# A change to a kernel

A Trainium2 kernel in raw Bass. Each change is traced through the code before it is run; then its result is given, and at the end why.

## The inputs

From the reference program:

~~~python
D_MODEL = 1024
BATCH = 1
SEQ = 128
DEPTH = 2
DEC_BATCH = 1
DEC_SEQ = 512
PAST_LEN = 128
GRID_W = 64
N_ATT_LAYERS = (DEPTH + 1) // 2
N_SSD_LAYERS = DEPTH // 2
EPS = 1e-6
MIX_W = D_MODEL
DA_HEADS = 4
DA_HD = 64
DA_QK_W = DA_HEADS * 2 * DA_HD
DA_V_W = DA_HEADS * 2 * DA_HD
POOL_W = MIX_W - DA_V_W
POOL_WINDOWS = (2, 4, 8, 16)
POOL_GROUPS = 4
POOL_GC = POOL_W // POOL_GROUPS
ATT_IN_W = 2 * DA_QK_W + DA_V_W + POOL_W
Q_BLOCK = 128
ROPE_THETA = 10000.0
ROPE_NF = DA_HD // 4
SSD_DI = 2 * D_MODEL
SSD_HEADDIM = 64
SSD_HEADS = SSD_DI // SSD_HEADDIM
SSD_GROUPS = 4
SSD_STATE = 128
SSD_CONV = 3
SSD_CHUNK = 128
SSD_XBC_W = SSD_DI + 2 * SSD_GROUPS * SSD_STATE
SSD_IN_W = SSD_DI + SSD_XBC_W + 2 * SSD_HEADS
D_FF = 2816
FFN_CONV = 3
kernel_name = "hybrid_diffusion_diffattn_pool_ssd_step"
~~~

The reference program's inputs, by name, type and shape:

~~~text
x_prompt: float32 [1, 128, 1024]
x_sample: float32 [1, 512, 1024]
cache_k: float32 [1, 1, 128, 4, 2, 64]
cache_v: float32 [1, 1, 128, 4, 128]
state_ssm_fwd: float32 [1, 1, 32, 64, 128]
state_ssm_bwd: float32 [1, 1, 32, 64, 128]
c: float32 [1, 1024]
c_ctx: float32 [1024]
ada_w: float32 [2, 1024, 6144]
ada_b: float32 [2, 6144]
norm_mix_g: float32 [2, 1024]
norm_ffn_g: float32 [2, 1024]
att_w_in: float32 [1, 1024, 2048]
att_lambda: float32 [1, 4, 64]
att_subln_g: float32 [1, 128]
pool_w: float32 [1, 4, 128, 128]
pool_scale: float32 [1, 512]
att_w_out: float32 [1, 1024, 1024]
ssd_w_in: float32 [1, 1024, 5184]
ssd_conv_w: float32 [1, 3, 3072]
ssd_conv_b: float32 [1, 3072]
ssd_dt_bias: float32 [1, 2, 32]
ssd_a_log: float32 [1, 2, 32]
ssd_d: float32 [1, 32]
ssd_norm_g: float32 [1, 2048]
ssd_w_out: float32 [1, 2048, 1024]
ffn_w_up: float32 [2, 1024, 5632]
ffn_conv_w: float32 [2, 3, 5632]
ffn_conv_b: float32 [2, 5632]
ffn_w_down: float32 [2, 2816, 1024]
final_norm_g: float32 [1024]
~~~

## The kernel

This version passes the check below. Parts that the changes do not touch are left out, as marked.

~~~python
import math
from contextlib import ExitStack
import numpy as np
import concourse.bass as bass
from concourse import mybir
F32 = mybir.dt.float32
F32R = mybir.dt.float32r
ALU = mybir.AluOpType
ACT = mybir.ActivationFunctionType
AXX = mybir.AxisListType.X
P = 128
D = 1024
KD = D // P
NP_, NS = 128, 512
W = NP_ + 1 + NS + 1
# ... lines 16 to 18 left out
CHUNKS = 1 + NS // P
# ... lines 20 to 25 left out
DI = 2048
GROUPS = 4
GH = 8
EPS = 1e-6
# ... lines 30 to 33 left out
T_E = T_F0 + FFN_TILES
T_O = T_E + 40
T_F1 = T_O + 16
T_END = T_F1 + FFN_TILES
A_B, A_E, A_O = T_B, T_E, T_O
A_F1 = A_O + 8
END = 229344
def chunk_col(c):
    return 0 if c == 0 else S0 + (c - 1) * P
# ... lines 43 to 54 left out
    after = {}
    def put(t, q, *ev):
        after.setdefault((t, q), []).append(ev)
# ... lines 58 to 109 left out
def ssd_schedule():
    after = {}
    def put(e, q, *ev):
        after.setdefault((e, q), []).append(ev)
# ... lines 114 to 116 left out
    for g in range(GROUPS):
# ... lines 118 to 123 left out
        slots = [(b + 7 + i // 2, i % 2) for i in range(0, 40)]
        for i, c in enumerate((4, 3, 2, 0)):
            put(*slots[i], "csb", g, c)
        for c in range(CHUNKS):
            at = (3, 6, 10, 13, 16)[c]
            put(*slots[at], "cb", g, c)
            if c < 4:
                put(*slots[at], "csf", g, c)
            put(*slots[at + 2], "yd", g, c)
            if c:
                put(*slots[at + 3], "yo", g, c)
# ... lines 135 to 142 stand in the diff
            out.append(("mm", e, q))
            out += sorted(after.pop((e, q), []), key=lambda ev: ev[1])
# ... lines 145 to 153 left out
G_AT = {ev: i + 1 for i, ev in enumerate(ev for ev in ATT if ev[0] in ("rbO", "pool"))}
# ... lines 155 to 160 left out
class Steps:
    def __init__(self, eng, sem):
        self.eng, self.sem, self.n, self.off = eng, sem, 0, 0
    def __call__(self, instruction):
        instruction.then_inc(self.sem, 1)
        self.n += 1
    def wait(self):
        self.eng.wait_ge(self.sem, self.off + self.n)
# ... lines 169 to 176 left out
def build(nc, A, O):
    with ExitStack() as ctx:
        base = -(-nc.sbuf_base // 32) * 32
        top = [base]
        def at(name, shape, dt, offset):
            t = nc.alloc_sbuf_tensor_at(name, shape, dt, offset=offset)
            return t, offset + -(-4 * int(np.prod(shape[1:])) // 32) * 32
# ... lines 184 to 186 left out
        def phase(start, end=END):
# ... lines 188 to 201 left out
        ones = fixed("ones", [P, P])
# ... lines 203 to 207 left out
        small = fixed("small", [P, 64])
        dtb_bc = fixed("dtb_bc", [P, 64])
        a_bc = fixed("a_bc", [P, 64])
        d_bc = fixed("d_bc", [P, 32])
        h_at = top[0]
# ... lines 213 to 218 stand in the diff
        yg, _ = at("yg", [P, 2 * KD, W], F32, g_at)
        dt_T, _ = at("dt_T", [64, W], F32, g_at)
        y_lo, _ = at("y_lo", [P, 2 * KD, W], F32R, g_at)
        ada0 = [at(f"ada0_{i}", [P, KD, 2 * P], F32, g_at + i * KD * 2 * P * 4)[0] for i in range(5)]
        ada0_lo = [at(f"ada0_lo{i}", [P, KD, 2 * P], F32R, g_at + i * KD * 2 * P * 4)[0] for i in range(5)]
# ... lines 224 to 228 left out
        ada1 = [fixed("ada1_0", [P, KD, 2 * P]), at("ada1_1", [P, KD, 2 * P], F32, END - 3 * ada_size)[0]]
        ada1_lo = [at(f"ada1_lo{i}", [P, KD, 2 * P], F32R, (ada_at, END - 3 * ada_size)[i])[0] for i in range(2)]
        ada_hi = [at(f"ada_hi{i}", [P, KD, 2 * P], F32R, END - (2 - i) * ada_size)[0] for i in range(2)]
        x_at = top[0]
        xT = fixed("xT", [P, KD, W])
        rest_at = top[0]
        a = phase(rest_at)
        sq = [a(f"sq{i}", [P, W]) for i in range(2)]
        diag = a("diag", [P, CHUNKS, P])
        tn = [a(f"tn{i}", [P, W]) for i in range(2)]
# ... lines 239 to 244 stand in the diff
        a("_pad_d", [P, CHUNKS, P])
        for _i in range(2):
# ... lines 247 to 278 left out
        bT = [a(f"bT{i}", [P, W]) for i in range(2)]
# ... lines 280 to 287 stand in the diff
        st_b = a("st_b", [P, 4, 512])
# ... lines 289 to 309 left out
        def bank(b, n=512, o=0):
            return ps[:, 512 * b + o:512 * b + o + n]
        def sem(name):
            return ctx.enter_context(nc.semaphore(name))
        raw_in = [sem(f"raw_in{i}") for i in range(4)]
        ada0_in = [sem(f"ada0_in{i}") for i in range(5)]
        ada1_in = [sem("ada1_in0"), sem("ada1_in1")]
        consts_in, par_dma, x_dma, bcast_in, wdt_in, ones_done = (sem(n) for n in
                                                       ("consts_in", "par_dma", "x_dma", "bcast_in", "wdt_in", "ones_done"))
        x_spilled, x_back, rope_in, ck_dma, cv_dma0, cv_dma1 = (sem(n) for n in (
            "x_spilled", "x_back", "rope_in", "ck_dma", "cv_dma0", "cv_dma1"))
        inv_in = sem("inv_in")
        k_stored, v_stored, acs_stored, st_in_dma, st_stored, fg_in = (sem(n) for n in (
            "k_stored", "v_stored", "acs_stored", "st_in_dma", "st_stored", "fg_in"))
        R_in, R_used = [sem("R_in0"), sem("R_in1")], sem("R_used")
        w_hi_done, w_split, mm_done = sem("w_hi_done"), sem("w_split"), sem("mm_done")
        acc_free_dve, acc_free_act = sem("acc_free_dve"), sem("acc_free_act")
        dve_step, act_step = sem("dve_step"), sem("act_step")
        par_ps, par_done, svec_done, memset_done, xt_ps, xt_done, wdt_hi_done, lam_e = (sem(n) for n in (
            "par_ps", "par_done", "svec_done", "memset_done", "xt_ps", "xt_done", "wdt_hi_done", "lam_e"))
# ... lines 330 to 335 stand in the diff
        qkv_raw, q_roped, k_roped, v_done, smax, pexp, att_a = (sem(n) for n in (
            "qkv_raw", "q_roped", "k_roped", "v_done", "smax", "pexp", "att_a"))
        aT_done, o_copied, o_sqd, o_ms, o_root, o_dg, o_n, o_hi, pool_in, pool_y, pool_hi, g_ready = (sem(n) for n in (
            "aT_done", "o_copied", "o_sqd", "o_ms", "o_root", "o_dg", "o_n", "o_hi", "pool_in", "pool_y", "pool_hi",
            "mix_ready"))
        ffn_id, ffn_silu, hm_done, ffn_hi, f_ready = (sem(n) for n in ("ffn_id", "ffn_silu", "hm_done", "ffn_hi",
                                                                       "ffn_ready"))
        dtT_mm, dtT_copied, dt_xb, dt_exp, da_done, acs_mm, acs_done, tot_w, acs_exp, wst_done, acsT_ps, acsT_done = (
            sem(n) for n in ("dtT_mm", "dtT_copied", "dt_xb", "dt_exp", "da_done", "acs_mm", "acs_done", "tot_w", "acs_exp",
                             "wst_done", "acsT_ps", "acsT_done"))
        ssd_mm, ssd_free_act, ssd_free_dve = sem("ssd_mm"), sem("ssd_free_act"), sem("ssd_free_dve")
        conv_id, conv_silu, zs_done, tok_done, xw_done, st_done, seg_done, seg_exp, cbm_done, W_done, y_done = (
            sem(n) for n in ("conv_id", "conv_silu", "zs_done", "tok_done", "xw_done", "st_done", "seg_done",
                             "seg_exp", "cbm_done", "W_done", "y_done"))
        st_copied, yg_done = sem("st_copied"), sem("yg_done")
        yn_hi, y_ready, y_sqd, y_ss, yr_ms, yr_root, yr_dg, yr_rb, yr_done = (sem(n) for n in (
            "yn_hi", "y_ready", "y_sqd", "y_ss", "yr_ms", "yr_root", "yr_dg", "yr_rb", "yr_done"))
        fin_ps, fin_y, so_x, da_read, pmat_in = sem("fin_ps"), sem("fin_y"), sem("so_x"), sem("da_read"), sem("pmat_in")
        y_stored = [sem("y_stored0"), sem("y_stored1")]
        block = ctx.enter_context(nc.Block())
        def pcol(name, i=0):
            return par[:, PARAM_AT[name] + i:PARAM_AT[name] + i + 1]
# ... lines 358 to 363 stand in the diff
        acc_ends, count = [], {"act": 0, "dve": 0}
# ... lines 365 to 369 left out
            acc_ends.append((who, count[who]))
# ... lines 371 to 376 stand in the diff
        def ssd_end(key):
# ... lines 378 to 385 left out
        def ssd_col(e):
            kind, m = ssd_tile(e)
            return m * P if kind == "z" else DI + m * P
# ... lines 389 to 399 left out
        def ada_bufs(s, half=None):
# ... lines 401 to 404 left out
        def ada_landed(s, half=None):
# ... lines 406 to 410 left out
        def _(sp):
# ... lines 412 to 468 left out
            sp.dma_start(wdt[:, :, :], w_ssd[:, :, DI + 3072:DI + 3072 + 64]).then_inc(wdt_in, 16)
# ... lines 470 to 474 left out
            sp.dma_start(scr_x, xT[:, :, :]).then_inc(x_spilled, 16)
# ... lines 476 to 511 left out
            sp.dma_start(xT[:, :, :], scr_x).then_inc(x_back, 16)
# ... lines 513 to 580 left out
            for e in range(40):
                load(e % 4, T_E + e, w_ssd[:, :, ssd_col(e):ssd_col(e) + P])
                if e == 3:
                    sp.wait_ge(acc_free_dve, dve_accs(A_E - 1))
                    sp.dma_start(scr_x, xT[:, :, :]).then_inc(x_spilled, 16)
# ... lines 586 to 602 left out
            sp.dma_start(xT[:, :, :], scr_x).then_inc(x_back, 16)
# ... lines 604 to 619 left out
        def _(pool):
            nc.gpsimd.memset(ones[:, :], 1.0).then_inc(ones_done, 1)
# ... lines 622 to 643 left out
        def _(pe):
            mm, tr = nc.tensor.matmul, nc.tensor.transpose
# ... lines 646 to 662 left out
            def ada_step(s, half=None):
                _, hi, lo, _ = ada_bufs(s, half)
# ... lines 665 to 667 left out
                for k in range(KD):
                    if k:
                        mm(bank(6, 2 * P)[0:2, :], svec4[:, k, 0:2], lo[:, k, :], start=False, stop=False)
                    ins = mm(bank(6, 2 * P)[0:4, :], svec4[:, k, :], hi[:, k, :], start=k == 0, stop=k == KD - 1)
                    if not k:
                        mm(bank(6, 2 * P)[0:2, :], svec4[:, k, 0:2], lo[:, k, :], start=False, stop=False)
                ins.then_inc(ada_mm, 1)
            def ada_turn(s, half=None, b=5):
                row = ada_bufs(s, half)[3]
                pe.wait_ge(ada_rows, s + 1)
                if not (isinstance(s, int) and s == 0):
                    pe.wait_ge(mod_done, s)
# ... lines 680 to 691 stand in the diff
                return mm(bank(pair + 1), ones[:, :], src[:, 1:CHUNKS, :], start=True, stop=True)
            def norm_rb(n):
# ... lines 694 to 704 left out
            for k in range(KD):
                if k >= 2:
                    pe.wait_ge(xt_done, k - 1)
                b = 4 if k % 2 == 0 else 2
                for c in range(CHUNKS):
# ... lines 710 to 718 stand in the diff
            ada_turn(7, b=0)
            norm_rb(0)
# ... lines 721 to 726 left out
            for ev in ATT:
                kind = ev[0]
                if kind == "mm":
                    _, t, q = ev
# ... lines 731 to 738 left out
                if kind == "S":
                    _, h, j = ev
# ... lines 741 to 772 left out
                elif kind == "T":
                    _, h, j = ev
# ... lines 775 to 779 left out
                elif kind == "PV":
                    _, h, j = ev
# ... lines 782 to 800 left out
                elif kind == "pool":
# ... lines 802 to 804 left out
                    for half, cols in enumerate(HALVES):
                        ins = mm(bank(b, HALF, 512 - HALF) if half == 0 else bank(b + 1, W - HALF), pmat[:, g, :],
                                 pooled[:, cols], start=True, stop=True)
                ins.then_inc(att_mm, 1)
            def out_tile(m, slot, t, n, ready=None):
                begin(t, m + A_B if isinstance(m, int) else None)
# ... lines 811 to 813 left out
            for m in range(8):
                out_tile(m, m % 2, T_B + m, 1, mix_wait if m == 0 else None)
                for s in ADA_B[m]:
# ... lines 817 to 826 stand in the diff
                for p, (m0, n) in enumerate(PARTS):
                    tp, ap = t0 + 2 * m0 + 8 * p, a0 + 2 * m0 + 8 * p
                    s0 = ADA_F + 16 * p
                    def pair(i, peeled, ada):
                        for half in range(2):
                            t = tp + 2 * i + half
                            pe.wait_ge(w_split, t + 1)
                            pe.wait_ge(acc_free_dve, dve_accs(ap) + 2 * i + half - 2)
                            steps(t, half, half, h_hi, h_lo, range(KD),
                                  ready=h_wait(n_) if peeled and p == 0 and half == 0 else None
# ... lines 837 to 852 left out
                    td, ad = tp + 2 * n, ap + 2 * n
                    def down(i, peeled):
                        for half in range(2):
                            t = td + 2 * i + half
                            pe.wait_ge(w_split, t + 1)
# ... lines 858 to 878 stand in the diff
                pe.wait_ge(y_ready, k + 1)
                part = k // KD
                for half in range(2):
                    if k % KD == 0:
                        pe.wait_ge(w_split, T_O + 2 * part + half + 1)
                    if k == 0:
                        pe.wait_ge(*acc_free(A_O + half - 2))
                    ins = steps(None, half, half, y_hi, y_lo, (k % KD,), k_of=lambda _: k, first=part == 0,
# ... lines 887 to 896 stand in the diff
                    who, n = SSD_END[u - 4]
                    pe.wait_ge(ssd_free_act if who == "act" else ssd_free_dve, n)
                return 4 + u % 4
            for ev in SSD:
                kind = ev[0]
                if kind == "mm":
                    _, e, q = ev
# ... lines 904 to 928 left out
                if kind == "sum":
                    pe.wait_ge(da_done, 1)
                    b = ssd_begin(ev + (0,))
                    for c in range(CHUNKS):
                        for d_, m_ in enumerate((m_le, m_ge)):
                            ins = mm(bank(b, 32, 64 * c + 32 * d_), m_, da3[:, c, 32 * d_:32 * d_ + 32], start=True,
# ... lines 935 to 937 left out
                    mm(bank(b, 320), ones[:, :], da, start=True, stop=True).then_inc(ssd_mm, 1)
                    continue
                if kind == "acsT":
                    pe.wait_ge(acs_done, 1)
                    for i in range(2):
                        b = ssd_begin(ev + (i,))
                        for c in (range(4) if i == 0 else (4,)):
                            ins = tr(bank(b, P, P * (c % 4))[0:64, :], acs[:, c, :], ident)
# ... lines 946 to 952 stand in the diff
                    for i in range(2):
                        b = ssd_begin(ev + (i,))
                        for c in (range(1, CHUNKS) if i == 0 else (0,)):
                            ins = tr(bank(b, P, (c - 1) * P if i == 0 else 0),
                                     bT[g % 2][:, chunk_col(c):chunk_col(c) + P], ident)
# ... lines 958 to 994 left out
                elif kind == "yo":
# ... lines 996 to 999 left out
                    for d_ in range(2):
                        b = ssd_begin(ev + (d_,))
                        src = st_f[c % 2][:, :] if d_ == 0 else st_b[:, c - 1, :]
                        mm(bank(b), cT[g % 2][:, cols], src, start=True, stop=True).then_inc(ssd_mm, 1)
# ... lines 1004 to 1019 left out
            def so_pair(i):
                for part in range(2):
                    for half in range(2):
                        pe.wait_ge(w_split, 4 * i + (T_O + 2 * part + half + 1))
                        if part == 0:
# ... lines 1025 to 1039 stand in the diff
                if c >= 2:
                    pe.wait_ge(fin_y, c - 1)
                b = 4 if c % 2 == 0 else 2
                for k in range(KD):
                    ins = tr(bank(b + k // 4, P, (k % 4) * P), xT[:, k, chunk_col(c):chunk_col(c) + P], ident)
                ins.then_inc(fin_ps, 1)
        @block.scalar
        def _(act):
# ... lines 1048 to 1051 left out
            for s_, name in enumerate(("c_ctx", "c")):
# ... lines 1053 to 1056 left out
            def ada_high(s, half=None):
                raw_, hi, _, _ = ada_bufs(s, half)
                act.wait_ge(*ada_landed(s, half))
                if not (isinstance(s, int) and s < 2):
# ... lines 1061 to 1065 left out
            for k in range(KD):
                act.wait_ge(xt_ps, k + 1)
                b = 4 if k % 2 == 0 else 2
# ... lines 1069 to 1077 stand in the diff
                l, j = n // 2, 3 * (n % 2)
                for k in range(KD):
                    act.wait_ge(t_done, 8 * n + k + 1)
                    for s_, cols in enumerate((slice(0, NP_), slice(S0, S0 + NS))):
# ... lines 1082 to 1091 left out
            A_(small[:, 18:20], small[:, 16:18], ACT.Exp).then_inc(lam_e, 1)
# ... lines 1093 to 1095 left out
            for ev in ATT:
                kind = ev[0]
                if kind == "mm":
                    _, t, q = ev
# ... lines 1100 to 1125 left out
                elif kind == "S":
                    _, h, j = ev
                    n = 5 * h + j
                    for c in range(2):
# ... lines 1130 to 1135 left out
                        A_(prob[j % 2][:, c, 0:P if j == 0 else KEYS], src, ACT.Exp, bias=small[:, i:i + 1],
                           scale=SCALE, accum_out=small[:, i + 4:i + 5]).then_inc(att_free_act, 1)
                elif kind == "T":
                    _, h, j = ev
# ... lines 1140 to 1142 left out
                elif kind == "PV":
                    _, h, j = ev
# ... lines 1145 to 1149 left out
                    if j == 4:
                        act.wait_ge(*att_end(ev))
                        A_(o_sq[:, 0:NP_], o_sb[:, 0:NP_], ACT.Square)
                        A_(o_sq[:, S0:S0 + NS], o_sb[:, S0:S0 + NS], ACT.Square).then_inc(o_sqd, 1)
                elif kind == "ssO":
                    act.wait_ge(*att_end(ev))
                    A_(small[:, 40:45], small[:, 32:37], ACT.Sqrt).then_inc(o_root, 1)
# ... lines 1157 to 1160 left out
                elif kind == "pool":
                    g = ev[1]
                    act.wait_ge(*att_end(ev))
# ... lines 1164 to 1178 stand in the diff
            def ffn(l, t0, a0):
                wc, bcol = PARAM_AT["ffn_conv_w"] + l * 132, PARAM_AT["ffn_conv_b"] + l * 44
                n_ = 2 * l + 1
                for p, (m0, n) in enumerate(PARTS):
                    tp, ap = t0 + 2 * m0 + 8 * p, a0 + 2 * m0 + 8 * p
                    f0 = FT * l + m0
                    def pair(i, ada):
                        for half, buf in enumerate((cg, cv)):
# ... lines 1187 to 1199 left out
                        act.wait_ge(acc_free_dve, 2 * i + dve_accs(ap))
                        A_(sg[:, :], cg[:, :], ACT.Silu).then_inc(ffn_silu, 1)
                        act.wait_ge(hm_done, i + (f0 + 1))
                        dst = g_hi[:, i, :] if isinstance(i, int) else g_hi[:, bass.ds(i, 1), :]
# ... lines 1204 to 1209 left out
                                pair(i, lo_ < n_ada)
                    if p == 2:
# ... lines 1212 to 1218 stand in the diff
            ffn(0, T_F0, T_F0)
            norm(2)
# ... lines 1221 to 1228 left out
            def y_high(k):
                if k == 0:
# ... lines 1231 to 1239 stand in the diff
            for ev in SSD:
                kind = ev[0]
                if kind == "mm":
                    _, e, q = ev
# ... lines 1244 to 1248 left out
                    if what == "z":
                        A_(yg[:, m, :], acc(e % 2), ACT.Silu).then_inc(acc_free_act, 1)
# ... lines 1251 to 1257 left out
                    buf = conv_buf(e)
                    A_(buf[:, :], acc(e % 2), ACT.Identity, bias=conv_row("ssd_conv_b", m),
                       scale=conv_row("ssd_conv_w", 24 + m)).then_inc(conv_id, 1)
                    act.wait_ge(acc_free_dve, dve_accs(A_E + e))
# ... lines 1262 to 1268 stand in the diff
                    step(A_(dt_e, dt_x, ACT.Abs))
                    step.wait()
# ... lines 1271 to 1317 left out
            act.wait_ge(yr_ms, 1)
# ... lines 1319 to 1325 stand in the diff
            norm(3)
            ffn(1, T_F1, A_F1)
            act.wait_ge(ms_done, 5)
            A_(small[:, 8:13], small[:, 0:5], ACT.Sqrt).then_inc(root_done, 1)
        @block.vector
        def _(dve):
            tt, ts, stt, cp = nc.vector.tensor_tensor, nc.vector.tensor_scalar, nc.vector.scalar_tensor_tensor, \
# ... lines 1333 to 1336 left out
            step(nc.vector.memset(xT[:, :, NP_:S0], 0.0))
            step(nc.vector.memset(xT[:, :, W - 1:W], 0.0))
            def h_zeros():
                for t_ in (h_hi, h_lo):
# ... lines 1341 to 1347 stand in the diff
            step.wait()
            cp(par[:, 512:N_PARAM], bank(5, N_PARAM - 512)).then_inc(par_done, 1)
            def ada_low(s, half=None):
                raw_, hi, lo, _ = ada_bufs(s, half)
# ... lines 1352 to 1356 left out
            def mod_evac(s, b=5):
                dve.wait_ge(ada_cols, s + 1)
                if isinstance(s, int):
# ... lines 1360 to 1362 left out
                tt(dst, bank(b, 4).rearrange("p (a b) -> p a b", b=2), bc(bias, 2, 2), ALU.add).then_inc(mod_done, 1)
            def gains(n, after):
# ... lines 1365 to 1367 left out
                g0 = PARAM_AT[name] + 8 * l
# ... lines 1369 to 1381 stand in the diff
                def low(k):
                    dve.wait_ge(h_hi_done, 8 * n + k + 1)
                    for s_, cols in RANGES:
                        ins = stt(h_lo[:, k, cols], tn[k % 2][:, cols], modc(l, j, k, s_), f32(h_hi[:, k, cols]),
                                  ALU.add, ALU.subtract)
                        (step(ins) if s_ == 0 else ins.then_inc(h_ready, 1))
                for k in range(KD):
                    if k >= 2:
                        dve.wait_ge(h_ready, 8 * n + k - 1)
                    for s_, cols in RANGES:
                        rbp = bank(4, P) if s_ == 0 else bank(5)
                        ins = stt(tn[k % 2][:, cols], xT[:, k, cols], gain1[:, n, k, s_:s_ + 1], rbp, ALU.mult,
# ... lines 1394 to 1398 left out
            dve.wait_ge(svec_done, 2)
# ... lines 1400 to 1405 stand in the diff
            step(tt(lam_in[:, 2, :], lam_in[:, 2, :], lam_in[:, 3, :], ALU.mult))
            step.wait()
            step(nc.vector.tensor_reduce(small[:, 16:17], lam_in[:, 0, :], AXX, ALU.add))
            nc.vector.tensor_reduce(small[:, 17:18], lam_in[:, 2, :], AXX, ALU.add).then_inc(lam_s, 1)
# ... lines 1410 to 1441 left out
            for ev in ATT:
                kind = ev[0]
                if kind == "mm":
                    _, t, q = ev
                    if q != 3:
                        continue
                    if t >= 12:
# ... lines 1449 to 1454 left out
                        cp(pb[0][:, 152:152 + NS], src[:, S0:S0 + NS]).then_inc(acc_free_dve, 1)
                        dve.wait_ge(acc_free_dve, dve_accs(t))
# ... lines 1457 to 1477 left out
                if kind in ("rotq", "rotk"):
# ... lines 1479 to 1487 left out
                    if kind == "rotq":
# ... lines 1489 to 1494 left out
                        nc.vector.memset(small[:, 62:63], 0.0).then_inc(q_roped, 1)
                    else:
# ... lines 1497 to 1501 left out
                        nc.vector.memset(small[:, 61:62], 0.0).then_inc(k_roped, 1)
                elif kind == "S":
                    _, h, j = ev
# ... lines 1505 to 1512 left out
                elif kind == "T":
                    _, h, j = ev
# ... lines 1515 to 1524 left out
                    stt(att[j % 2][:, 0:n], prob[j % 2][:, 1, 0:n], small[:, 58:59], att[j % 2][:, 0:n], ALU.mult,
                        ALU.add).then_inc(att_a, 1)
                    dve.wait_ge(att_a, 5 * h + j + 1)
                    t_before[j % 2] = ATT_USE[ev]
                elif kind == "ssO":
                    h = ev[1]
                    b = att_wait(ev)
                    ts(small[:, 32:37], bank(b, 5), 1.0 / P, EPS, ALU.mult, ALU.add).then_inc(att_free_dve, 1)
# ... lines 1533 to 1561 left out
            def residual(l, j, m, slot):
                for s_, cols in RANGES:
                    if isinstance(m, int):
                        x_, gate = xT[:, m, cols], modc(l, j, m, s_)
                    else:
                        x_ = xT[:, bass.ds(m, 1), cols]
                        gate = mod[:, bass.ds(m + (l * 48 + j * 8), 1), s_:s_ + 1]
                    ins = stt(x_, acc(slot)[:, cols], gate, x_, ALU.mult, ALU.add)
                    (step(ins) if s_ == 0 else ins.then_inc(acc_free_dve, 1))
            dve.wait_ge(x_back, 16)
            for m in range(8):
# ... lines 1573 to 1576 left out
                    if s > 8:
                        mod_evac(s - 1)
# ... lines 1579 to 1585 stand in the diff
                wc = PARAM_AT["ffn_conv_w"] + l * 132
                n_ = 2 * l + 1
                for p, (m0, n) in enumerate(PARTS):
# ... lines 1589 to 1591 left out
                    def pcol_at(r):
                        return par[:, r:r + 1] if isinstance(r, int) else par[:, bass.ds(r, 1)]
                    def pair(i, ada):
                        for half, buf in enumerate((cg, cv)):
# ... lines 1596 to 1602 left out
                            stt(buf[:, 0:W - 1], src[:, 1:W], pcol_at(m + (wc + 88)), buf[:, 0:W - 1], ALU.mult,
                                ALU.add).then_inc(acc_free_dve, 1)
# ... lines 1605 to 1611 left out
                        dve.wait_ge(acc_free_dve, 2 * i + (dve_accs(ap) + 1))
# ... lines 1613 to 1625 left out
                    td = tp + 2 * n
                    def down(i):
# ... lines 1628 to 1638 stand in the diff
            step.wait()
            norm(2)
# ... lines 1641 to 1645 left out
            def series(powers):
                for k in powers:
                    chain(tt(dt_p, dt_p, dt_z, ALU.mult))
                    chain(ts(dt_p, dt_p, 1.0 / k, None, ALU.add))
            def time_steps(e):
# ... lines 1651 to 1659 left out
                elif e == 2:
                    series((5, 3, 1))
                    chain(stt(dt_p, dt_p, 2.0, dt_s, ALU.mult, ALU.mult))
                    chain(stt(dt[:, :, :], c64(dt_x), 0.0, c64(dt_p), ALU.max, ALU.add))
# ... lines 1664 to 1670 left out
            def y_low(k):
                dve.wait_ge(yn_hi, k + 1)
# ... lines 1673 to 1678 stand in the diff
                if i >= 2:
                    dve.wait_ge(ssd_mm, SSD_USE[CS_LIST[i - 2]] + 1)
                tt(h64(xw[i % 2][:, :]), h64(x_tok[g % 2][:, c, :]), per_head(wst, c, 0 if kind == "csf" else 1, g),
                   ALU.mult).then_inc(xw_done, 1)
            n_id = 0
            for ev in SSD:
                kind = ev[0]
                if kind == "mm":
                    _, e, q = ev
# ... lines 1688 to 1691 left out
                    buf = bT[g % 2] if i == 0 else cT[g % 2] if i == 1 else cx
# ... lines 1693 to 1697 left out
                    stt(buf[:, 0:W - 1], src[:, 1:W], par[:, row + 48:row + 49], buf[:, 0:W - 1], ALU.mult, ALU.add
                        ).then_inc(acc_free_dve, 1)
# ... lines 1700 to 1702 left out
                if kind == "dtT":
                    b = ssd_wait(ev)
                    tt(c64(dt_x), c64(bank(b, 320)), bc(dtb_bc[:, :], 1, CHUNKS), ALU.add).then_inc(ssd_free_dve, 1)
                    dve.wait_ge(*ssd_end(ev))
                    nc.vector.memset(small[:, 60:61], 0.0).then_inc(dt_xb, 1)
                    time_steps(0)
                    continue
                if kind == "sum":
# ... lines 1711 to 1716 left out
                    nc.vector.memset(small[:, 60:61], 0.0).then_inc(acs_done, 1)
                    continue
                if kind == "acsT":
                    dve.wait_ge(acs_exp, 1)
# ... lines 1721 to 1728 stand in the diff
                xt = x_tok[g % 2][:, c, :]
# ... lines 1730 to 1732 left out
                elif kind in ("csb", "csf"):
# ... lines 1734 to 1741 left out
                    if c == 0:
# ... lines 1743 to 1746 left out
                        nc.vector.memset(small[:, 60:61], 0.0).then_inc(st_done, 1)
                    else:
# ... lines 1749 to 1751 left out
                        tt(new, st_tmp[:, :], bank(b), ALU.add).then_inc(ssd_free_dve, 1)
                        dve.wait_ge(*ssd_end(ev))
                        nc.vector.memset(small[:, 60:61], 0.0).then_inc(st_done, 1)
# ... lines 1755 to 1771 left out
                elif kind == "yd":
# ... lines 1773 to 1780 left out
                    tt(y_, y_, bank(b), ALU.add).then_inc(ssd_free_dve, 1)
                    dve.wait_ge(*ssd_end(ev))
                    if c == 0:
                        nc.vector.memset(small[:, 60:61], 0.0).then_inc(y_done, 1)
                elif kind == "yo":
                    y_ = y1[c % 2][:, :]
                    for d_ in range(2):
# ... lines 1788 to 1790 left out
                        ins = tt(y_, y_, y2[:, :], ALU.add)
# ... lines 1792 to 1796 left out
                elif kind == "yT":
# ... lines 1798 to 1800 left out
                    dst = yg[:, 4 * g:4 * g + 4, chunk_col(c):chunk_col(c) + P]
# ... lines 1802 to 1809 stand in the diff
            dve.wait_ge(yr_rb, 1)
# ... lines 1811 to 1814 left out
            def so_residual(i):
                for half in range(2):
                    m = 2 * i + half
                    dve.wait_ge(mm_done, 4 * i + (T_O + 2 + half + 1))
                    buf = tn[half]
                    for s_, cols in RANGES:
                        gate = modc(1, 2, m, s_) if isinstance(m, int) else \
                            mod[:, bass.ds(m + (48 + 16), 1), s_:s_ + 1]
                        ins = stt(buf[:, cols], acc(half)[:, cols], gate, rbs[:, cols], ALU.mult, ALU.mult)
                        (step(ins) if s_ == 0 else ins.then_inc(acc_free_dve, 1))
                    dve.wait_ge(acc_free_dve, 2 * i + (dve_accs(A_O) + half))
                    for s_, cols in RANGES:
# ... lines 1827 to 1839 stand in the diff
            dve.wait_ge(fg_in, 16)
            for c in range(CHUNKS):
# ... lines 1842 to 1845 left out
                stt(y_out[c % 2][:, :], src, small[:, 48 + c:49 + c], fg_bc[:, :], ALU.mult, ALU.mult
# ... lines 1847 to 1872 left out
        for at, n in ((0, NP_), (NP_, NS)):
# ... lines 1874 to 1892 left out
~~~

## The check

Each version is built for the chip and then run in the instruction-level simulator with its race detector on. The run must end, and the outputs must be finite and agree with the reference within bounds. A version can fail by a data race, a semaphore race, a deadlock, NaN or inf, wrong values, a read of memory that it has not written, or a refusal by the build. The simulator fills memory that was never written with NaN and refuses most reads of bytes that still belong to an earlier tile. The race detector takes semaphore waits and drains, with what follows from them, as order. Queue order serves between TensorE's matmuls and transposes, except in the row-tile case below; on another engine it does not order a compute instruction's write after an earlier compute instruction's read, whatever the distance. It also counts as data races, when nothing orders them, two engines on one PSUM bank and 32-partition quadrant, reads included; two matmuls from different row tiles of one tiling mode into one bank and quadrant; and two Pool instructions in which different Q7 cores both read or both write the same 16 partitions, the cores being counted from each operand's start partition. A wait on an engine's compute instruction covers its earlier compute instructions. Most reads of SBUF or PSUM bytes last written under another tensor's name are refused, padding included.

## Change 1, to the kernel above

~~~diff
--- before.py
+++ after.py
@@ -135,8 +135,11 @@
             put(*slots[at + 5], "yT", g, c)
         put(*slots[10], "stT", g)
         if g == GROUPS - 1:
-            for k in range(12):
-                put(*slots[7 + k], "yn", g, k)
+            for i, ks in ((6, (0, 1)), (10, (2, 3, 4)), (13, (5, 6, 7)), (16, (8, 9, 10, 11))):
+                for k in ks:
+                    put(*slots[i], "ynorm", g, k)
+            for k, i in enumerate((8, 9, 11, 12, 13, 14, 15, 16, 17, 18, 19, 20)):
+                put(*slots[i], "yout", g, k)
     out = []
     for e in range(40):
         for q in range(2):
@@ -213,6 +216,7 @@
         h_hi = fixed("h_hi", [P, KD, W], F32R)
         h_lo = fixed("h_lo", [P, KD, W], F32R)
         y_hi, _ = at("y_hi", [P, 2 * KD, W], F32R, h_at)
+        sums0, _ = at("sums0", [P, W], F32, (h_at + (2 * KD - 1) * W * 4) // 32 * 32)
         g_at = top[0]
         g_hi = fixed("g_hi", [P, KD, W], F32R)
         g_lo = fixed("g_lo", [P, KD, W], F32R)
@@ -239,6 +243,7 @@
         cg, cv, sg, hm = (a(n, [P, W]) for n in ("cg", "cv", "sg", "hm"))
         rbs = a("rbs", [P, W])
         ada_row = [a(f"ada_row{i}", [P, 2 * P]) for i in range(2)]
+        sums_ = a("sums", [P, W])
         a = phase(rest_at, END - 2 * ada_size)
         for _i in range(2):
             a(f"_pad{_i}", [P, W])
@@ -280,8 +285,9 @@
         cT = [a(f"cT{i}", [P, W]) for i in range(2)]
         b_tok = [a(f"b_tok{i}", [P, CHUNKS, P]) for i in range(2)]
         x_tok = [a(f"x_tok{i}", [P, CHUNKS, 512]) for i in range(2)]
-        y_sq = (bT[0], cT[0])
         cx = a("cx", [P, W])
+        y_sums, y_sq = bT[0], (cT[0], x_tok[0][:, :, :].rearrange("p c n -> p (c n)")[:, 0:W])
+        y_sq_end = (cT[0], bT[1])
         R = a("R", [P, 2, GH, P])
         xdt = a("xdt", [P, 2, 512])
         xw = [a(f"xw{i}", [P, 512]) for i in range(2)]
@@ -330,6 +336,7 @@
         abc_done, lam_s = sem("abc_done"), sem("lam_s")
         ada_hi_done, ada_split, ada_mm, ada_rows, ada_cols, mod_done = (sem(n) for n in (
             "ada_hi_done", "ada_split", "ada_mm", "ada_rows", "ada_cols", "mod_done"))
+        sq_added, y_added = sem("sq_added"), sem("y_added")
         sq_ready, ss_done, ms_done, root_done, diag_done, rb_done, t_done, h_hi_done, h_ready = (sem(n) for n in (
             "sq_ready", "ss_done", "ms_done", "root_done", "diag_done", "rb_done", "t_done", "h_hi_done", "h_ready"))
         att_mm, att_free_act, att_free_dve = sem("att_mm"), sem("att_free_act"), sem("att_free_dve")
@@ -358,6 +365,8 @@
         def modc(layer, j, k, s):
             i = layer * 48 + j * 8 + k
             return mod[:, i, s:s + 1]
+        def sums(n):
+            return sums0[:, :] if n == 0 else sums_[:, :]
         def acc_free(a_):
             ends = acc_ends[a_]
             return (acc_free_act if ends[0] == "act" else acc_free_dve), ends[1]
@@ -371,6 +380,8 @@
         def dve_accs(a_):
             assert acc_ends[a_][0] == "dve"
             return acc_ends[a_][1]
+        def y_squares(k):
+            return y_sums[:, :] if k == 0 else (y_sq if k < 12 else y_sq_end)[k % 2][:, 0:W]
         def att_end(key):
             who, n = ATT_END[ATT_USE[key]]
             return (att_free_act if who == "act" else att_free_dve), n
@@ -680,12 +691,11 @@
                 for j in range(2):
                     ins = mm(bank(b, 2, 2 * j), row[0:4, j * P:(j + 1) * P], pick[0:4, 0:2], start=True, stop=True)
                 ins.then_inc(ada_cols, 1)
-            def ss(n, m, buf):
-                pe.wait_ge(sq_ready, 8 * n + m + 1)
+            def ss(n):
+                pe.wait_ge(sq_added, 7 * n + 7)
                 for c in range(CHUNKS):
-                    ins = mm(bank(7, 1, c), buf[:, chunk_col(c):chunk_col(c) + P], ones[:, 0:1],
-                             start=isinstance(m, int) and m == 0 and c == 0,
-                             stop=isinstance(m, int) and m == 7 and c == CHUNKS - 1, skip_group_check=True)
+                    ins = mm(bank(7, 1, c), sums(n)[:, chunk_col(c):chunk_col(c) + P], ones[:, 0:1], start=True,
+                             stop=True)
                 ins.then_inc(ss_done, 1)
             def rb(src, pair=4):
                 mm(bank(pair, P), ones[:, :], src[:, 0, :], start=True, stop=True)
@@ -710,9 +720,7 @@
                     ins = tr(bank(b, P) if c == 0 else bank(b + 1, P, (c - 1) * P), x_in[:, c, k * P:(k + 1) * P],
                              ident)
                 ins.then_inc(xt_ps, 1)
-                if k >= 1:
-                    ss(0, k - 1, sq[(k - 1) % 2])
-            ss(0, 7, sq[1])
+            ss(0)
             for s in range(1, 8):
                 ada_step(s)
                 ada_turn(s - 1, b=0)
@@ -817,10 +825,8 @@
                     ada_step(s)
                     if s > 8:
                         ada_turn(s - 1)
-                if m:
-                    ss(1, m - 1, sq[(m - 1) % 2])
             ada_turn(19)
-            ss(1, 7, sq[1])
+            ss(1)
             norm_rb(1)
             def ffn(l, t0, a0):
                 n_ = 2 * l + 1
@@ -858,21 +864,10 @@
                             pe.wait_ge(acc_free_dve, dve_accs(ad) + 2 * i + half - 2)
                             ready = (lambda k: pe.wait_ge(f_ready, FT * l + m0 + k + 1)) if peeled and half == 0 else None
                             steps(t, half, half, g_hi, g_lo, range(n), n=n, ready=ready).then_inc(mm_done, 1)
-                            if p == 2 and not (peeled and half == 0):
-                                ss(n_ + 1, 2 * i + half - 1, sq[(half + 1) % 2]) if peeled else \
-                                    ss_later(n_ + 1, 2 * i + half - 1, sq[(half + 1) % 2])
                     down(0, True)
                     with pe.Fori(1, 4) as i:
                         down(i, False)
-                ss_end(n_ + 1, 7, sq[1])
-            def ss_later(n, m, buf, end=False):
-                pe.wait_ge(sq_ready, m + (8 * n + 1))
-                for c in range(CHUNKS):
-                    ins = mm(bank(7, 1, c), buf[:, chunk_col(c):chunk_col(c) + P], ones[:, 0:1], start=False,
-                             stop=end and c == CHUNKS - 1, skip_group_check=True)
-                ins.then_inc(ss_done, 1)
-            def ss_end(n, m, buf):
-                ss_later(n, m, buf, True)
+                ss(n_ + 1)
             ffn(0, T_F0, T_F0)
             norm_rb(2)
             def y_part(k):
@@ -887,10 +882,6 @@
                                 last=part == 1)
                     if k % KD == KD - 1:
                         ins.then_inc(mm_done, 1)
-                for c in range(CHUNKS):
-                    ins = mm(bank(1, 1, 400 + c), y_sq[k % 2][:, chunk_col(c):chunk_col(c) + P], ones[:, 0:1],
-                             start=False, stop=k == 15 and c == 4, skip_group_check=True)
-                ins.then_inc(y_ss, 1)
             def ssd_begin(key):
                 u = SSD_USE[key]
                 if u >= 4:
@@ -946,7 +937,7 @@
                         ins.then_inc(ssd_mm, 1)
                     continue
                 g = ev[1]
-                if kind == "yn":
+                if kind == "yout":
                     y_part(ev[2])
                 elif kind == "trB":
                     pe.wait_ge(conv_silu, 6 * g + 1)
@@ -1025,15 +1016,16 @@
                             pe.wait_ge(acc_free_dve, 2 * i + (half + dve_accs(A_O) - 2))
                         steps(None, half, half, y_hi, y_lo, range(KD), k_of=lambda k: 8 * part + k, first=part == 0,
                               last=part == 1).then_inc(mm_done, 1)
-                        if part == 0:
-                            ss_later(3, 2 * i + (half - 2), sq[half])
             for k in range(12, 16):
                 y_part(k)
+            pe.wait_ge(y_added, 15)
+            for c in range(CHUNKS):
+                ins = mm(bank(6, 1, c), y_sums[:, chunk_col(c):chunk_col(c) + P], ones[:, 0:1], start=True, stop=True)
+            ins.then_inc(y_ss, 1)
             y_rb()
             with pe.Fori(1, 4) as i:
                 so_pair(i)
-            ss_later(3, 6, sq[0])
-            ss_end(3, 7, sq[1])
+            ss(3)
             norm_rb(3)
             ffn(1, T_F1, A_F1)
             for c in range(CHUNKS):
@@ -1069,9 +1061,9 @@
                 A_(xT[:, k, 0:NP_], bank(b, P), ACT.Copy)
                 A_(xT[:, k, S0:S0 + NS], bank(b + 1), ACT.Copy).then_inc(xt_done, 1)
                 act.wait_ge(xt_done, k + 1)
-                if k >= 2:
-                    act.wait_ge(ss_done, k - 1)
-                A_(sq[k % 2][:, :], xT[:, k, :], ACT.Square).then_inc(sq_ready, 1)
+                if k >= 3:
+                    act.wait_ge(sq_added, k - 2)
+                A_(sq[k % 2][:, :] if k else sums(0), xT[:, k, :], ACT.Square).then_inc(sq_ready, 1)
             def norm(n):
                 act.wait_ge(ms_done, n + 1)
                 A_(small[:, 8:13], small[:, 0:5], ACT.Sqrt).then_inc(root_done, 1)
@@ -1164,15 +1156,19 @@
                     A_(g_hi[:, 4 + g, :], pmul[:, :], ACT.Copy).then_inc(pool_hi, 1)
             def square(n, m, free, buf):
                 act.wait_ge(*free)
-                act.wait_ge(ss_done, m + (8 * n - 1))
-                A_(buf[:, :], xT_at(m), ACT.Square).then_inc(sq_ready, 1)
+                if isinstance(m, int) and m == 0:
+                    act.wait_ge(ss_done, n)
+                    buf = sums(n)
+                else:
+                    act.wait_ge(sq_added, 7 * n if isinstance(m, int) and m < 2 else m + (7 * n - 2))
+                A_(buf, xT_at(m), ACT.Square).then_inc(sq_ready, 1)
             def xT_at(m):
                 return xT[:, m, :] if isinstance(m, int) else xT[:, bass.ds(m, 1), :]
             act.wait_ge(x_back, 16)
             for m in range(8):
                 for s in ADA_B[m]:
                     ada_high(s)
-                square(1, m, (acc_free_dve, dve_accs(A_B + m)), sq[m % 2])
+                square(1, m, (acc_free_dve, dve_accs(A_B + m)), sq[m % 2][:, :])
             norm(1)
             def taps_of(name, row):
                 return par[:, bass.ds(row, 1)] if not isinstance(row, int) else par[:, row:row + 1]
@@ -1212,7 +1208,7 @@
                         ad = ap + 2 * n
                         def down(i):
                             for half in range(2):
-                                square(n_ + 1, 2 * i + half, (acc_free_dve, 2 * i + (dve_accs(ad) + half)), sq[half])
+                                square(n_ + 1, 2 * i + half, (acc_free_dve, 2 * i + (dve_accs(ad) + half)), sq[half][:, :])
                         down(0)
                         with act.Fori(1, 4) as i:
                             down(i)
@@ -1231,9 +1227,9 @@
                     act.wait_ge(mm_done, T_E + 40)
                 act.wait_ge(*ssd_end(("yT", k // 4, 4)))
                 A_(y_hi[:, k, :], yg[:, k, :], ACT.Copy, scale=pcol("ssd_norm_g", k)).then_inc(yn_hi, 1)
-                if k >= 2:
-                    act.wait_ge(y_ss, k - 1)
-                A_(y_sq[k % 2][:, :], yg[:, k, :], ACT.Square).then_inc(y_sqd, 1)
+                if k >= 3:
+                    act.wait_ge(y_added, k - 2)
+                A_(y_squares(k), yg[:, k, :], ACT.Square).then_inc(y_sqd, 1)
             def conv_buf(e):
                 g, i = divmod(e, 10)
                 return bT[g % 2] if i == 0 else cT[g % 2] if i == 1 else cx
@@ -1262,7 +1258,7 @@
                     A_(buf[:, :], buf[:, :], ACT.Silu).then_inc(conv_silu, 1)
                     continue
                 g = ev[1]
-                if kind == "yn":
+                if kind == "ynorm":
                     y_high(ev[2])
                 elif kind == "dtT":
                     act.wait_ge(dt_xb, 1)
@@ -1319,7 +1315,7 @@
             A_(small[:, 8:13], small[:, 0:5], ACT.Sqrt).then_inc(yr_root, 1)
             def so_squares(i):
                 for half in range(2):
-                    square(3, 2 * i + half, (so_x, 2 * i + (half + 1)), sq[half])
+                    square(3, 2 * i + half, (so_x, 2 * i + (half + 1)), sq[half][:, :])
             so_squares(0)
             with act.Fori(1, 4) as i:
                 so_squares(i)
@@ -1341,7 +1337,6 @@
                     step(nc.vector.memset(t_[:, :, NP_:S0].bitcast(F32), 0.0))
                     step(nc.vector.memset(t_[:, :, W - 1:W].bitcast(F32), 0.0))
                 step.wait()
-            h_zeros()
             nc.vector.memset(small[:, 63:64], 0.0).then_inc(memset_done, 1)
             dve.wait_ge(par_ps, 1)
             step(cp(par[:, 0:512], bank(4)))
@@ -1369,13 +1364,20 @@
                 step(stt(gain1[:, n, :, :], mod[:, l * 48 + j * 8:l * 48 + j * 8 + 8, :], 1.0,
                          bc(par[:, g0:g0 + 8], 2, 2), ALU.add, ALU.mult))
             def inv_root(n):
-                dve.wait_ge(ss_done, 8 * n + 8)
+                dve.wait_ge(ss_done, n + 1)
                 ts(small[:, 0:5], bank(7, 5), 1.0 / D, EPS, ALU.mult, ALU.add).then_inc(ms_done, 1)
                 dve.wait_ge(root_done, n + 1)
                 step(nc.vector.reciprocal(small[:, 48:53], small[:, 8:13]))
                 step.wait()
+            def add_square(n, m, buf):
+                dve.wait_ge(sq_ready, m + (8 * n + 1))
+                if not (isinstance(m, int) and m == 1):
+                    dve.wait_ge(sq_added, m + (7 * n - 1))
+                tt(sums(n), sums(n), buf[:, :], ALU.add).then_inc(sq_added, 1)
             def norm(n):
                 inv_root(n)
+                if n in (0, 3):
+                    h_zeros()
                 tt(diag[:, :, :], bc(ident, 1, CHUNKS), bc(small[:, 48:53], 2, P), ALU.mult).then_inc(diag_done, 1)
                 dve.wait_ge(rb_done, n + 1)
                 l, j = n // 2, 3 * (n % 2)
@@ -1400,6 +1402,8 @@
             step(tt(svec4[:, :, 2:4], svec[:, :, :], f32(svec4[:, :, 0:2]), ALU.subtract))
             ada_low(0)
             ada_row_out(0)
+            for k in range(1, KD):
+                add_square(0, k, sq[k % 2])
             ada_low(1)
             dve.wait_ge(bcast_in, 64)
             step(tt(lam_in[:, 0, :], lam_in[:, 0, :], lam_in[:, 1, :], ALU.mult))
@@ -1579,7 +1583,10 @@
                 dve.wait_ge(mod_done, ADA_B[m][-1])
                 dve.wait_ge(mm_done, T_B + m + 1)
                 residual(0, 2, m, m % 2)
+                if m >= 2:
+                    add_square(1, m - 1, sq[(m - 1) % 2])
             mod_evac(19)
+            add_square(1, 7, sq[1])
             gains(1, 20)
             norm(1)
             def ffn(l, t0, a0):
@@ -1628,11 +1635,14 @@
                         for half in range(2):
                             dve.wait_ge(mm_done, 2 * i + (td + half + 1))
                             residual(l, 5, 2 * i + half, half)
+                            if p == 2 and not isinstance(i, int):
+                                add_square(n_ + 1, 2 * i + (half - 1), sq[1 - half])
                     down(0)
                     with dve.Fori(1, 4) as i:
                         step.turn(i - 1, 2)
                         down(i)
                     step.leave(3)
+                add_square(n_ + 1, 7, sq[1])
             ffn(0, T_F0, T_F0)
             gains(2, 48)
             gains(3, 48)
@@ -1673,6 +1683,10 @@
                 dve.wait_ge(y_sqd, k + 1)
                 stt(y_lo[:, k, :], yg[:, k, :], pcol("ssd_norm_g", k), f32(y_hi[:, k, :]), ALU.mult, ALU.subtract
                     ).then_inc(y_ready, 1)
+                if k:
+                    if k > 1:
+                        dve.wait_ge(y_added, k - 1)
+                    tt(y_sums[:, :], y_sums[:, :], y_squares(k), ALU.add).then_inc(y_added, 1)
             def weigh(ev):
                 kind, g, c = ev
                 i = CS_AT[ev]
@@ -1721,8 +1735,9 @@
                     tt(wst[:, :, :], wst[:, :, :], dt[:, :, :], ALU.mult).then_inc(da_read, 1)
                     dve.wait_ge(da_read, 1)
                     continue
-                if kind == "yn":
+                if kind == "ynorm":
                     y_low(ev[2])
+                if kind in ("ynorm", "yout"):
                     continue
                 g = ev[1]
                 c = ev[2] if len(ev) > 2 else 0
@@ -1802,8 +1817,8 @@
                     tt(dst, bank(b).rearrange("p (q n) -> p q n", q=4), dst, ALU.mult).then_inc(ssd_free_dve, 1)
             for k in range(12, 16):
                 y_low(k)
-            dve.wait_ge(y_ss, 16)
-            ts(small[:, 0:5], bank(1, 5, 400), 1.0 / DI, EPS, ALU.mult, ALU.add).then_inc(yr_ms, 1)
+            dve.wait_ge(y_ss, 1)
+            ts(small[:, 0:5], bank(6, 5), 1.0 / DI, EPS, ALU.mult, ALU.add).then_inc(yr_ms, 1)
             dve.wait_ge(yr_root, 1)
             chain(nc.vector.reciprocal(small[:, 48:53], small[:, 8:13]))
             tt(diag[:, :, :], bc(ident, 1, CHUNKS), bc(small[:, 48:53], 2, P), ALU.mult).then_inc(yr_dg, 1)
@@ -1827,13 +1842,15 @@
                         x_ = xT[:, m, cols] if isinstance(m, int) else xT[:, bass.ds(m, 1), cols]
                         ins = tt(x_, x_, buf[:, cols], ALU.add)
                         (step(ins) if s_ == 0 else ins.then_inc(so_x, 1))
+                    if not isinstance(i, int):
+                        add_square(3, 2 * i + (half - 1), sq[1 - half])
             so_residual(0)
             with dve.Fori(1, 4) as i:
                 step.turn(i - 1, 4)
                 dve.wait_ge(so_x, 2 * i)
                 so_residual(i)
             step.leave(3)
-            h_zeros()
+            add_square(3, 7, sq[1])
             norm(3)
             ffn(1, T_F1, A_F1)
             inv_root(4)
~~~

### Trace

1. The hunks, in order.
- Schedule: `yn` splits into `ynorm` (slots 6, 10, 13, 16) and `yout` (slots 8 to 20).
- `sums0` aliases the tail of `h_lo`; `sums_` joins the first rest phase.
- `y_sums` is `bT[0]`, `y_sq` is `(cT[0], x_tok[0])`, and `y_sq_end` is `(cT[0], bT[1])`.
- New semaphores are `sq_added` and `y_added`.
- PE: per-tile `ss` becomes one per norm in bank 7. The y sum moves from bank 1 to bank 6.
- ACT: square destinations and waits change.
- DVE: `add_square`, the y adds, `h_zeros` moved into `norm` for n = 0 and 3, new `ss_done` and `y_ss` counts.

2. Does every `yout` follow its `ynorm`? For k = 0, slot 8 follows 6. For k = 2, 11 follows 10. For k = 5, 14 follows 13. For k = 8, 17 follows 16. For k = 11, 20 follows 16. PE waits `pe.wait_ge(y_ready, k + 1)`. DVE supplies it at an earlier list position, in rising k. Both tuples carry k in `ev[2]`.

3. `sums0` bytes. W = 642, so one row is 2568 B and `h_hi` plus `h_lo` take 41088 B. With `h_at` 32-aligned, the offset is 38520 rounded down to 38496, and the end is 41064, inside 41088. `sums0` covers the last six columns of `h_lo[6]` and all but the last six of `h_lo[7]`. ACT writes it at k = 0 with `else sums(0)`; DVE and PE read it under that name. `h_zeros` runs after `dve.wait_ge(ss_done, n + 1)`, so PE has read it. Norm 0 then writes columns 0..127 and 129..640 of every `h_lo` row, and the zeros cover 128 and 641. No stale name remains.

4. The removed early `h_zeros()` also held a `step.wait()` after the xT gap memsets. Does ACT's read of `xT[:, k, :]` lose its order? The increment of `memset_done` follows those memsets on DVE, and a wait on an engine's compute instruction covers its earlier compute instructions. The ACT line that waits for it is left out, but its target stays behind the memsets. For norms 1 and 2 the zeros of norm 0 remain; y_hi destroys them only before norm 3, which rewrites them.

5. Prologue progress. ACT at k = 3 waits `sq_added >= 1`. DVE reaches its first add after `ada_low(0)` and `ada_row_out(0)`. Could this circle through PE? PE runs `ada_step(s)` for s from 1 after `ss(0)`, and the transpose loop has no `ada_step`, so step 0 must precede the loop, in left-out lines. ACT's high part of step 0 must then precede its own loop, or the starting version would already hang, since its first `xt_ps` would come after `ada_step(0)`. The adds therefore proceed: k = 1 needs `sq_ready >= 2`, k = 7 needs 8. ACT k = 3 reuses `sq[1]` after add 1; k = 7 waits 5, the add of `sq[1]` at k = 5. PE waits 7.

6. Counts for n = 1. ACT m = 0 waits `ss_done >= 1` and writes `sums_`. For m = 1 it waits `sq_added >= 7`, for m = 2 again 7, for m = 3 it waits 8 (add 1), for m = 7 it waits 12 (add 5). DVE adds m-1 from m = 2 on, then 7 after `mod_evac(19)`; the total is 14, which `7 * n + 7` asks. ACT m needs add m-2, issued by DVE in turn m-1. Add m-1 needs square m-1, which ACT performs before the ada work of turn m. No cycle.

7. The Fori forms, n = 2. The peeled trip adds nothing. With i = 1: half 0 adds m = 1 from `sq[1]`, waiting `sq_ready >= 18` and `sq_added >= 14`; half 1 adds m = 2 from `sq[0]`, waiting 15. With i = 3 the adds are 5 and 6, and 7 follows the loop: 21 in all. ACT at m = 4 waits 16, the add of m = 2, already issued after residual 3. n = 3 and n = 4 repeat this to 28 and 35. `add_square` issues no `step`, so `step.turn(i - 1, 2)` and `step.turn(i - 1, 4)` still match two and four steps.

8. Data order of the sums. The first add waits for ACT's m = 1, which covers m = 0 on that engine. Each later add waits for the previous increment, as the Trainium skill's Vector page requires for a same-engine read-after-write. ACT's next m = 0 waits `ss_done >= n`, after PE's read. Bank 7: PE's write follows `sq_added`, hence DVE's earlier reads, and ACT's through `sq_ready`. Each column is its own `start=True, stop=True` matmul. The Trainium skill's PSUM page says the flag clears bits and leaves data, so columns 0 to 4 survive with nothing to accumulate.

9. y squares: is each buffer free? At slot 6 of the last group, ACT k = 0 waits `mm_done >= T_E + 40`. If a group base is 10*g (that line is left out), group 2's last `yo` is at tile 36, before PE's tile 39, so `bT[0]` and `cT[0]` are free. `x_tok[0]` is read by DVE, which that wait may not cover. The last such read, `yd` of group 2, precedes its `ssd_free_dve`. PE's later SSD tiles wait on such frees through `ssd_begin`, and ACT consumes later PE tiles of group 3; the exact ACT lines are left out, but this chain runs several tiles deep. `bT[1]` is first overwritten at k = 13, after `ssd_end(("yT", 3, 4))`, past every group 3 matmul on PE.

10. Reuse: k = 3 waits `y_added >= 1` (add 1 from `x_tok[0]`); k = 4 waits 2 (`cT[0]`); k = 12 waits 10; k = 13 waits 11, and `bT[1]` is fresh; k = 15 waits 13, the add of `bT[1]`. Total 15. At slot 10 ACT k = 4 waits for DVE k = 2, whose inputs ACT issued two turns earlier. No cycle.

11. Bank 6 without `ssd_begin`: does an SSD reader still hold it? `pe.wait_ge(y_added, 15)` follows DVE's whole SSD list, and through `y_sqd` 16 also ACT's. DVE then reads it after `y_ss >= 1`. The old sum in bank 1 is gone with its reader.

12. Overlays. `sums_` sits at rest offset 9*2592 + 2560 + 2048 = 27936, ending at 30528. Other phases share these bytes. Engine users are ordered: `square(1, 0)` follows the first out tile's residual, and `square(3, 0)` follows `so_x`, itself after `y_ss`. DMAs that load or store buffers there, and the wait before `x_back`, are in left-out SP lines. `bT[1]` lies between `bT[0]` and `cT[0]`, both already used through k = 15, so it adds no range there. `x_tok[0]` is last read at slot 16, before the final `yT`. A left-out wait on an old `ss_done` or `y_ss` count cannot be seen.

13. Weighing. All printed counts close: 7 per norm, 5 `ss_done`, 15 `y_added`, 1 `y_ss`. The riskiest new access is ACT's square into `x_tok[0]`, ordered by the SSD bank frees together with `act.wait_ge(mm_done, T_E + 40)`; in the reuse it is closed by `act.wait_ge(y_added, k - 2)`. Next is `sums_` against unseen DMAs. No printed line gives a fault, so the forecast is that the version passes.

Verdict before the run: it passes the check (chance of passing: 75 in 100).

### Result

The version passed the check.

## Why change 1 passed

A near version read memory that it had not written, or went out of bounds:

~~~text
RuntimeError: Attempt to read data for sbuf tensor h_lo_64 (id: 21) accessed memory that's potentially conflicting with
  - sums0_66 (line 185, 
~~~

From that version to this one:

~~~diff
--- before.py
+++ after.py
@@ -1338,5 +1338,4 @@
                     step(nc.vector.memset(t_[:, :, W - 1:W].bitcast(F32), 0.0))
                 step.wait()
-            h_zeros()
             nc.vector.memset(small[:, 63:64], 0.0).then_inc(memset_done, 1)
             dve.wait_ge(par_ps, 1)
@@ -1378,4 +1377,6 @@
             def norm(n):
                 inv_root(n)
+                if n in (0, 3):
+                    h_zeros()
                 tt(diag[:, :, :], bc(ident, 1, CHUNKS), bc(small[:, 48:53], 2, P), ALU.mult).then_inc(diag_done, 1)
                 dve.wait_ge(rb_done, n + 1)
@@ -1851,5 +1852,4 @@
             step.leave(3)
             add_square(3, 7, sq[1])
-            h_zeros()
             norm(3)
             ffn(1, T_F1, A_F1)
~~~

`sums0` shares bytes with the tail of `h_lo`. `h_hi` and `h_lo` together take 41088 bytes, and `sums0` fills 38496 to 41064. It covers the last six columns of `h_lo` row 6 and the first 636 columns of row 7. Among those are two gap columns, 641 of row 6 and 128 of row 7.

`norm` writes only columns 0 to 127 and 129 to 640, so only `h_zeros()` writes the gaps. ACT fills `sums0` through `A_(sq[k % 2][:, :] if k else sums(0), ...)`. The line that keeps it right is `if n in (0, 3):` with `h_zeros()`, placed after `inv_root(n)`. There `dve.wait_ge(ss_done, n + 1)` has already covered PE's last read of the sums. The call for n = 3 restores the gaps after `y_hi` has used the region.

The near version zeroed before `sums0` was written, and norm 0 did not zero again. Its message names a read of `h_lo` that conflicts with `sums0`. The read is likely a matmul over the full row width. The deciding rule is the check's: most reads of bytes last written under another tensor's name are refused. On a chip the gaps would hold sums of squares instead of zeros, likely giving wrong values (not run).

The trace in hindsight. The forecast was right. Step 3 decided it: it recounted the overlap and placed `h_zeros` between PE's read of the sums and norm 0's writes, which is exactly what the near version lacked. Step 4 adds why norms 1 and 2 need no new zeros. Steps 4, 5, 9 and 12 rest partly on left-out lines: ACT's wait for `memset_done`, the place of ada step 0, the group base with the ACT lines of the last group, and the SP waits around the overlay of `sums_`. The result settles these doubts for the simulator, including any left-out wait on an old `ss_done` or `y_ss` count. Step 13 ranked the square into `x_tok[0]` as riskiest; the near run points to the gap columns under `sums0` instead.

To carry over. When a scratch tensor is laid over a buffer whose padding is zeroed once and never rewritten, compute which padding columns it covers, and check that the zeroing comes after the scratch's last read and before the buffer's next read.
